# A change to a kernel

A Trainium2 kernel in raw Bass. Each change is traced through the code before it is run; then its result is given, and at the end why.

## The inputs

From the reference program:

~~~python
D_MODEL = 1024
BATCH = 1
SEQ = 256
DEPTH = 1
A_HEADS = 8
A_HEAD_DIM = 64
A_WIDTH = A_HEADS * A_HEAD_DIM
MOBA_BLOCK = 256
MOBA_TOPK = 3
MOBA_QCHUNK = 32
ROPE_THETA = 10000.0
B_HEADS = 4
B_HEAD_DIM = 128
B_WIDTH = B_HEADS * B_HEAD_DIM
MLSTM_CHUNK = 64
CONV_WIDTH = 4
D_FF = ((8 * D_MODEL + 3 * 256 - 1) // (3 * 256)) * 256
NORM_EPS = 1e-6
IN_SIZES = [A_WIDTH, A_WIDTH, A_WIDTH,
            2 * B_WIDTH,
            B_WIDTH, B_WIDTH,
            B_HEADS, B_HEADS,
            D_MODEL, D_MODEL]
IN_WIDTH = sum(IN_SIZES)
IN_SPLITS = [int(s) for s in np.cumsum(IN_SIZES)[:-1]]
DEPTH_2 = 2
CHUNK = 64
HEAD_DIM = 64
N_SELF_HEADS = 12
N_DIFF_HEADS = 6
N_MEM_HEADS = 4
N_MEM = 256
SELF_WIDTH = N_SELF_HEADS * HEAD_DIM
MEM_WIDTH = N_MEM_HEADS * HEAD_DIM
IN_WIDTH_2 = 3 * SELF_WIDTH + MEM_WIDTH
LEFT_CHUNKS = 8
BAND = (LEFT_CHUNKS + 1) * CHUNK
REL_CLIP = 128
N_REL = 2 * REL_CLIP + 1
Q_BLOCK = 128
D_FF_2 = 2816
EPS = 1e-6
NEG_INF = -1e30
N_MIXERS = 2
def setup_inputs(seed=0):
    out = dict(first_inputs(seed))
    for name, value in second_inputs(seed + 1).items():
        if name != "x":
            out[name + "_2"] = value
    return out
def setup_inputs(seed=0):
    import zlib
    import numpy as np
    out = dict(_drawn_inputs(seed))
    spreads = {}
    factors = {'norm_mix_g': 3.149,
     'b_igate': 64.0,
     'mlstm_norm_g': 6.111,
     'norm_ffn_g': 3.304,
     'ffn1_norm_2': 4.41,
     'mix_norm_2': 3.773,
     'mem_norm_2': 8.0,
     'mem_q_norm_2': 8.0,
     'mem_k_norm_2': 8.0,
     'a_q_norm_2': 8.0,
     'a_k_norm_2': 8.0,
     'a_rel_bias_2': 4.225,
     'b_q_norm_2': 8.0,
     'b_k_norm_2': 7.133,
     'b_lambda_k1_2': 5.093,
     'b_lambda_k2_2': 5.672,
     'b_subln_2': 51.632,
     'ffn2_norm_2': 5.145}
    for name, (base, spread) in spreads.items():
        noise = np.random.default_rng([zlib.crc32(name.encode()), seed]).standard_normal(out[name].shape)
        drawn = base * np.exp(spread * noise) if base else spread * noise
        out[name] = __import__('jax').numpy.asarray(drawn.astype(out[name].dtype))
    for name, factor in factors.items():
        out[name] = (out[name] * factor).astype(out[name].dtype)
    return out
~~~

## The kernel

This version passes the check below. Parts that the changes do not touch are left out, as marked.

~~~python
import math
from contextlib import ExitStack
import numpy as np
import concourse.bass as bass
from concourse import mybir
F32 = mybir.dt.float32
F32R = mybir.dt.float32r
I32 = mybir.dt.int32
ACT = mybir.ActivationFunctionType
ALU = mybir.AluOpType
AX_X = mybir.AxisListType.X
P = 128
SEQ = 256
DM = 1024
RT = SEQ // P
KC = DM // P
EPS = 1e-6
MASKED = -1e30
AH, AD = 8, 64
BH, BD = 4, 128
CONV = 4
FF = 2816
SH, MH, HD = 12, 4, 64
DH = SH // 2
SW, MW = SH * HD, MH * HD
ZW = 3 * SW + MW
N_REL, REL_CLIP = 257, 128
LAM_INIT = 0.8 - 0.6 * math.exp(-0.3)
SCALE = HD ** -0.5
UW = 2048
STEPS = FF // 256
FF_UNITS = 3 * STEPS
QA, KA, VA, QKB, VB, OB, GA, GB = 0, 2, 4, 6, 10, 12, 14, 18
PROJ = 22
WO = [26, 108, 190]
FFU = [30, 63, 112, 145, 194]
MIXU = [96, 178]
MEMU = [106, 188]
N_UNITS = FFU[4] + FF_UNITS
assert WO[0] + 4 == FFU[0] and FFU[0] + FF_UNITS == FFU[1] and FFU[1] + FF_UNITS == MIXU[0]
assert MIXU[0] + 10 == MEMU[0] and MEMU[0] + 2 == WO[1] and WO[1] + 4 == FFU[2]
assert FFU[2] + FF_UNITS == FFU[3] and FFU[3] + FF_UNITS == MIXU[1] and WO[2] + 4 == FFU[4]
N_MIX, N_FFN, N_FIN, N_F1, N_M0, N_MEM0, N_F2, N_F3, N_M1, N_MEM1, N_F4 = range(11)
T_MIX, T_Y0, T_FFN, T_F1, T_M0, T_MEM0, T_Y1, T_F2, T_F3, T_M1, T_MEM1, T_Y2, T_F4 = range(13)
TURN_BANKS = {T_FFN: (2, 3, 6, 7)}
TURN_BANKS.update({T_M0: (0, 1, 4, 5), T_M1: (0, 1, 4, 5)})
TURN_BANKS.update({T_MEM0: (2, 3, 2, 3), T_MEM1: (2, 3, 2, 3), T_Y1: (0, 1, 2, 3), T_Y2: (0, 1, 2, 3)})
R_WO0, R_FF0, R_F1, R_WO1, R_F2, R_F3, R_WO2, R_F4 = range(8)
def place(n, r):
    if n in (N_FIN, N_F1):
        return 2 * N_FIN + 2 * r + n - N_FIN
    return 2 * n + r
ITEMS = [("A", rt, a, -1) for rt in range(RT) for a in range(AH // 2)]
ITEMS += [("M", rt, a, -1) for rt in range(RT) for a in range(BH // 2)]
for _layer, _kind in enumerate("RD"):
    ITEMS += [(_kind, rt, a, _layer) for rt in range(RT) for a in range(SH // 2)]
    ITEMS += [("X", rt, a, _layer) for rt in range(RT) for a in range(MH // 2)]
def s_bank(i):
    L = ITEMS[i][3]
    return 4 if L < 0 else 2 if i - IT0[L] in (13, 15) else 0
AHEAD = [(1, 11), (3, 12), (6, 13), (8, 14)]
IT0 = [12, 28]
N_IT = 16
SOFT = np.cumsum([k != "M" for k, *_ in ITEMS]).tolist()
DIFF = np.cumsum([k == "D" for k, *_ in ITEMS]).tolist()
STREAM0 = {"mix0": 22, "mem0": 32, "mix1": 34, "mem1": 44}
C_ID, C_MA, C_TRI, C_ONE, C_COS, C_SIN, C_MB, C_INV = 0, 128, 384, 512, 640, 768, 896, 1152
C_W = 1184
def shape_constants():
    c = np.zeros((P, C_W), np.float32)
    i = np.arange(P)
    c[:, C_ID:C_ID + P] = np.eye(P)
    c[:, C_MA + P:C_MA + 2 * P] = np.where(i[None, :] > i[:, None], MASKED, 0.0)
    c[:, C_TRI:C_TRI + P] = i[:, None] <= i[None, :]
    c[:, C_ONE:C_ONE + P] = 1.0
    half = AD // 2
    inv = np.float32(10000.0) ** (-np.arange(half, dtype=np.float32) / np.float32(half))
    for rt in range(RT):
        ang = ((rt * P + i).astype(np.float32)[:, None] * inv[None, :]).astype(np.float64)
        c[:, C_COS + rt * AD:C_COS + rt * AD + AD] = np.concatenate([np.cos(ang)] * 2, 1)
        c[:, C_SIN + rt * AD:C_SIN + rt * AD + AD] = np.concatenate([-np.sin(ang), np.sin(ang)], 1)
    c[0:64, C_MB + P + 64:C_MB + 2 * P] = MASKED
    c[:, C_INV:C_INV + 32] = np.float32(1.0) / (
        np.float32(10000.0) ** (np.arange(0, HD, 2, dtype=np.float32) / np.float32(HD)))
    return c
def build(nc, t, out):
    TWO_PI = 2 * math.pi
# ... lines 88 to 90 left out
    ROUND = 12582912.0
    PI_LIM = 3.1415925
    with ExitStack() as ctx:
        def sb(name, shape, dt=F32):
            return ctx.enter_context(nc.sbuf_tensor(name, shape, dt))
        def sem(name):
            return ctx.enter_context(nc.semaphore(name))
# ... lines 98 to 139 left out
        with nc.sbuf_tensor("first", [P, 2048], F32) as first, nc.sbuf_tensor("turned_a", [P, 2, 4, SEQ], F32R) as turned_a:
            qT, kT = turned_a[:, 0, :, :], turned_a[:, 1, :, :]
        heads_t = sb("heads_t", [P, 16, SEQ], F32R)
        ps = ctx.enter_context(nc.psum_tensor("ps", [P, 8, 512], F32))
        relx = nc.dram_tensor("relx", [SH, 512], F32).ap()
        def region(off, *shape, of=None):
            n = int(np.prod(shape))
            v = (of or work)[:, off:off + n]
            if len(shape) == 2:
                v = v.rearrange("p (a b) -> p a b", b=shape[1])
            if len(shape) == 3:
                v = v.rearrange("p (a b c) -> p a b c", b=shape[1], c=shape[2])
            return v
# ... lines 153 to 162 left out
        lamv = region(8408, 4, HD)
        z2 = region(0, RT, ZW)
        kv = region(5120, RT, 512)
        toep = region(6144, SH, SEQ)
        rt1 = region(6144, 512)
# ... lines 168 to 171 left out
        qk_lo = (heads_t[:, 12:16, :].rearrange("p (a b) c -> p a (b c)", a=2), hhi[:, :, :], hlo[:, :, :])
        qmT, kmT, qm_lo, km_lo = xhi[:, 0:2, :], xhi[:, 2:4, :], xlo[:, 0:2, :], xlo[:, 2:4, :]
        sil = pr[:, 0, :]
        hid = sc[:, 0, :]
# ... lines 176 to 185 left out
        sq_done, rstd_ready, xn_ready, pool_ms = sem("sq_done"), sem("rstd_ready"), sem("xn_ready"), sem("pool_ms")
        tr_ps, xhi_done, xlo_done = sem("tr_ps"), sem("xhi_done"), sem("xlo_done")
        acc_ready, res_done = sem("acc_ready"), sem("res_done")
        silu_done, h_mul, h_hi, h_ready = sem("silu_done"), sem("h_mul"), sem("h_hi"), sem("h_ready")
        stream_evac = sem("stream_evac")
        wif_hi, wif_lo = sem("wif_hi"), sem("wif_lo")
        gate_ps, gate_act, gate_dve = sem("gate_ps"), sem("gate_act"), sem("gate_dve")
# ... lines 193 to 200 left out
        zn_ready, y_ready = sem("zn_ready"), sem("y_ready")
# ... lines 202 to 207 left out
        N_CONST = 21
        def across(v):
            return bass.AP(tensor=v.tensor, offset=v.offset, ap=[[0, P]] + [list(x) for x in v.ap])
        block = ctx.enter_context(nc.Block())
        @block.sync
        def _(sp):
            def fill(u, slot, src, a):
                if not isinstance(u, int) or u >= 3:
                    sp.wait_ge(lo_done, u - 2)
                sp.dma_start(raw[:, slot, :].rearrange("p (a b) -> p a b", a=a), src)\
                    .then_inc(raw_full[slot], 16)
            def cols(w, k0, nk, c0, n):
                return w.rearrange("(k p) n -> p k n", p=P)[:, k0:k0 + nk, bass.ds(c0, n)]
            def rows(w, k0):
                return w.rearrange("(j c p) n -> p j (c n)", p=P, c=2)[:, bass.ds(k0, 1), :]
            def down(w, j):
                return w.rearrange("(j c p) n -> p j c n", p=P, c=2)[:, bass.ds(j, 1), :, :]\
                    .rearrange("p j c n -> p (j c) n")
            def wide(u, w, c0):
                for k in range(2):
                    fill(u + k, (u + k) % 3, cols(w, 4 * k, 4, c0, 512), 4)
            def ffn(u0, gate, g0, up, p0, dn):
                def gate_up(u, slot, j):
                    fill(u, slot, cols(gate, 0, KC, g0 + 256 * j, 256), KC)
                    fill(u + 1, (slot + 1) % 3, cols(up, 0, KC, p0 + 256 * j, 256), KC)
# ... lines 233 to 282 left out
            def load(dst, src):
                pool.dma_start(dst, src).then_inc(const_full, 16)
# ... lines 285 to 287 left out
            def load_gain(n):
                if n >= 2:
                    pool.wait_ge(xn_ready, 2 * place(n - 2, 1) + 2)
                pool.dma_start(gain[:, n % 2, :], across(norm_gain[n])).then_inc(gain_full[n % 2], 16)
            def norm(*ns):
                for c in [place(n, r) for r in range(RT) for n in ns]:
                    pool.wait_ge(sq_done, 2 * c + 2)
                    pool.tensor_scalar(ms[:, c:c + 1], ss[:, 2 * c:2 * c + 1], ss[:, 2 * c + 1:2 * c + 2], EPS,
                                       ALU.add, ALU.add)\
                        .then_inc(pool_ms, 1)
                    pool.wait_ge(pool_ms, c + 1)
                    pool.tensor_tensor(rstd[:, c:c + 1], ms[:, c:c + 1], mhalf[:, :], ALU.pow)\
                        .then_inc(rstd_ready, 1)
            def head_norm(e, n, size):
                pool.wait_ge(hss_ready, e + 1)
                pool.tensor_scalar(hms[:, e % 4, 0:n], hss[:, e % 4, 0:n], 1.0 / size, EPS, ALU.mult, ALU.add)\
                    .then_inc(hms_done, 1)
                pool.wait_ge(hms_done, e + 1)
                pool.tensor_tensor(hrs[:, e % 4, 0:n], hms[:, e % 4, 0:n], mhalf[:, :].to_broadcast([P, n]),
                                   ALU.pow).then_inc(hrs_ready, 1)
# ... lines 308 to 364 left out
        def _(act):
            def hi(u, slot, half=None):
                if half != 1:
                    act.wait_ge(raw_full[slot], 16 * (u // 3 + 1))
                    if u >= 3:
                        act.wait_ge(unit_used, u - 2)
                v = slice(0, UW) if half is None else slice(1024 * half, 1024 * half + 1024)
                ins = act.activation(whi[:, slot, v], raw[:, slot, v], ACT.Copy)
                if half != 0:
                    ins.then_inc(hi_done, 1)
            def hi_at(i, c):
                act.wait_ge(raw_full[c % 3], i * 32 + 16 * (c // 3 + 1))
                act.wait_ge(unit_used, i * 6 + (c - 2))
                act.activation(whi[:, c % 3, :], raw[:, c % 3, :], ACT.Copy).then_inc(hi_done, 1)
            def square(n, src, r, ready=None, junk=None):
                for h in range(2):
                    if ready:
                        act.wait_ge(ready[0], ready[1] + h + 1)
                    c = 2 * place(n, r) + h
                    v = slice(512 * h, 512 * h + 512)
                    act.activation(xn[:, r, v] if junk is None else junk[:, h, :], src[:, r, v], ACT.Square, scale=DM ** -0.5,
                                   accum_out=ss[:, c:c + 1]).then_inc(sq_done, 1)
            def turned(T, parts=range(4)):
                for b in parts:
                    act.wait_ge(tr_ps, 4 * T + b + 1)
                    bank = TURN_BANKS.get(T, range(4))[b]
                    act.activation(xhi[:, 2 * b:2 * b + 2, :].rearrange("p a b -> p (a b)"), ps[:, bank, :], ACT.Copy)\
                        .then_inc(xhi_done, 1)
            def head_square(e, src, n):
                if e >= 2:
                    act.wait_ge(hss_ready, e - 1)
                act.activation(sq[:, e % 2, 0:n], src, ACT.Square).then_inc(hsq_ready, 1)
# ... lines 397 to 409 left out
            def evac_pT(i):
                kind, r, a, L = ITEMS[i]
                n = (1 if kind == "D" else 2) * (2 if kind == "X" else r + 1) * P
                bank = 6 if L < 0 else 4 + i % 2
                act.wait_ge(pT_ready, i + 1)
                if i >= 2:
                    act.wait_ge(pv_ready, i - 1)
                act.activation(pT[:, i % 2, 0:n], ps[:, bank, 0:n], ACT.Copy).then_inc(pT_evac, 1)
            def ffn(f, u0, follow):
                j0 = STEPS * f
                def silu(J, u, bank):
                    act.wait_ge(unit_used, u)
                    if not isinstance(J, int) or J > 0:
                        act.wait_ge(h_mul, J)
                    act.activation(sil, ps[:, bank, :], ACT.Silu).then_inc(silu_done, 1)
# ... lines 425 to 458 left out
            def evac(n, dst, func=ACT.Copy):
                act.activation(dst, ps[:, n % 4, :], func).then_inc(stream_evac, 1)
            for u in range(PROJ):
                hi(u + 3, u % 3)
# ... lines 463 to 510 left out
                if u in (18, 20):
                    r = (u - 18) // 2
                    act.wait_ge(mh_ready, r + 1)
                    head_square(r, xn[:, r, 512:1024], 512)
            turned(T_Y0)
            for m in range(2):
                hi(PROJ + 3 + 2 * m, (PROJ + 3 + 2 * m) % 3)
# ... lines 518 to 522 left out
            def two(u):
                for c in (u, u + 1):
                    hi(c, c % 3)
            two(WO[0] + 3)
            for r in range(RT):
                square(N_FFN, res, r, (res_done, 4 * R_WO0 + 2 * r))
            turned(T_FFN)
            two(FFU[0] + 1)
            act.wait_ge(const_full, 16 * N_CONST)
# ... lines 532 to 535 left out
            for L in range(2):
                turned(T_F1 + 5 * L)
                two(FFU[1 + 2 * L] + 1)
                ffn(1 + 2 * L, FFU[1 + 2 * L], 2)
                u = MIXU[L]
                for r in range(RT):
                    square(N_M0 + 4 * L, res, r, (res_done, 4 * (R_F1 + 3 * L) + 2 * r))
                turned(T_M0 + 5 * L)
                two(u + 1)
                eb, tb, sb0, i0 = 2 + 10 * L, 8 * L, STREAM0[f"mix{L}"], IT0[L]
                def heads(tt, bank, dst, g):
                    act.wait_ge(tr_heads, tb + tt + 1)
                    act.activation(dst.rearrange("p a b -> p (a b)"), ps[:, bank, :], ACT.Copy,
                                   scale=1.0 if g is None else colg[:, g:g + 1]).then_inc(heads_hi, 1)
                def rows(s):
                    act.wait_ge(unit_used, u + 2 * s + 2)
                    for r in range(RT):
                        bank = (2 * s + 2 + r) % 4 if s < 5 else 2 + r
                        if s < 3:
                            head_square(eb + 2 * s + r, ps[:, bank, :], 512)
                        if s == 4:
                            head_square(eb + 6 + r, ps[:, bank, 256:512], MW)
                        if s == 5:
                            head_square(eb + 8 + r, ps[:, bank, 0:MW], MW)
                        dst = z2[:, r, 512 * s:512 * s + 512] if s < 5 else kv[:, r, :]
                        act.activation(dst, ps[:, bank, :], ACT.Copy).then_inc(stream_evac, 1)
                for m in range(8):
                    s = m // 2
                    if m < 7:
                        hi(u + m + 3, (u + m) % 3)
                    if m == 2:
                        act.wait_ge(mem_full, 16 * (L + 1))
                        for r in range(RT):
                            square(N_MEM0 + 4 * L, xn, r, junk=(pr, sc)[r])
                    if m % 2:
                        rows(s)
                        if 1 <= s <= 3:
                            for b in range(2):
                                tt = 2 * (s - 1) + b
                                heads(tt, 4 + tt % 4, qkT[:, 2 * tt:2 * tt + 2, :],
                                      (0 if tt < 3 else 1) if L == 0 else None)
                hi(u + 10, (u + 10) % 3)
                for k in range(N_IT + 3):
                    if 2 <= k < N_IT + 2:
                        evac_pT(i0 + k - 2)
                    if k == 2:
                        rows(4)
                    if k in (3, 4):
                        turned(T_MEM0 + 5 * L, range(2 * (k - 3), 2 * (k - 3) + 2))
                    if k == 8:
                        rows(5)
                    if k == 11:
                        heads(6, 3, qmT, 2 + 2 * L)
                        heads(7, 2, kmT, 3 + 2 * L)
                    for k0, c in AHEAD:
                        if k in (k0, k0 + 1):
                            hi(u + c, (u + c) % 3, k - k0)
                    if k < N_IT:
                        exps(i0 + k)
                    if L == 1 and k in (12, 14):
                        r = (k - 12) // 2
                        act.wait_ge(o_copied, 4 + r)
                        act.wait_ge(hss_ready, 22 + r)
                        act.activation(sq[:, :, :].rearrange("p a b -> p (a b)")[:, 0:SW], xn[:, r, 0:SW],
                                       ACT.Square).then_inc(hsq_ready, 1)
                turned(T_Y1 + 5 * L)
                two(WO[1 + L] + 3)
                for r in range(RT):
                    square(N_F2 + 4 * L, res, r, (res_done, 4 * (R_WO1 + 3 * L) + 2 * r))
                turned(T_F2 + 5 * L)
                two(FFU[2 + 2 * L] + 1)
                if L == 0:
                    ffn(2, FFU[2], 2)
                    for r in range(RT):
# ... lines 610 to 613 left out
        def _(dve):
            count = [0]
            def link(ins):
                count[0] += 1
                ins.then_inc(dve_chain, 1)
                dve.wait_ge(dve_chain, count[0])
            def lo(u, half=None):
                if half != 1:
                    dve.wait_ge(hi_done, u + 1)
                v = slice(0, UW) if half is None else slice(1024 * half, 1024 * half + 1024)
                ins = dve.tensor_tensor(wlo[:, u % 3, v], raw[:, u % 3, v], whi[:, u % 3, v], ALU.subtract)
                if half != 0:
                    ins.then_inc(lo_done, 1)
            def lo_at(i, c):
                dve.wait_ge(hi_done, i * 6 + (c + 1))
                dve.tensor_tensor(wlo[:, c % 3, :], raw[:, c % 3, :], whi[:, c % 3, :], ALU.subtract)\
                    .then_inc(lo_done, 1)
            def scaled(n, src, dst, r):
                c = place(n, r)
                dve.wait_ge(rstd_ready, c + 1)
                if r == 0:
                    dve.wait_ge(gain_full[n % 2], 16 * (n // 2 + 1))
                for h in range(2):
                    v = slice(512 * h, 512 * h + 512)
                    dve.scalar_tensor_tensor(out=dst[:, r, v], in0=src[:, r, v], scalar=rstd[:, c:c + 1],
                                             in1=gain[:, n % 2, v], op0=ALU.mult, op1=ALU.mult)\
                        .then_inc(xn_ready, 1)
            def turned(T, parts=range(4)):
                for b in parts:
                    dve.wait_ge(xhi_done, 4 * T + b + 1)
                    v = slice(2 * b, 2 * b + 2)
                    bank = TURN_BANKS.get(T, range(4))[b]
                    dve.tensor_tensor(xlo[:, v, :].rearrange("p a b -> p (a b)"), ps[:, bank, :],
                                      xhi[:, v, :].rearrange("p a b -> p (a b)"), ALU.subtract)\
                        .then_inc(xlo_done, 1)
            def head_sum(e, n, size, width=None):
                dve.wait_ge(hsq_ready, e + 1)
                src = sq[:, e % 2, 0:n * size] if width is None else sq[:, :, :].rearrange("p a b -> p (a b)")[:, 0:width]
                dve.tensor_reduce(hss[:, e % 4, 0:n], src.rearrange("p (h d) -> p h d", d=size), AX_X, ALU.add)\
                    .then_inc(hss_ready, 1)
            def head_rstd(e, n, size):
                dve.wait_ge(hrs_ready, e + 1)
                return hrs[:, e % 4, 0:n].unsqueeze(2).to_broadcast([P, n, size])
            def residual(idx, u_last, factor, r, banks=(4, 6)):
                for h in range(2):
                    if (r, h) < (1, 1):
                        dve.wait_ge(acc_ready, 3 * idx + 2 * r + h + 1)
                    else:
                        dve.wait_ge(unit_used, u_last + 1)
                    v = slice(512 * h, 512 * h + 512)
                    dve.scalar_tensor_tensor(out=res[:, r, v], in0=ps[:, banks[r] + h, :], scalar=factor,
                                             in1=res[:, r, v], op0=ALU.mult, op1=ALU.add).then_inc(res_done, 1)
            def rotate(v, h, cos, sin, t1, t2):
                n = h * HD
                v3 = v.rearrange("p (h d) -> p h d", d=HD)
                swapped = v.rearrange("p (h two d) -> p h two d", two=2, d=HD // 2)[:, :, ::-1, :]
                s4 = sin.rearrange("p (two d) -> p two d", two=2).unsqueeze(1).to_broadcast([P, h, 2, HD // 2])
                dve.tensor_tensor(t1[:, 0:n].rearrange("p (h d) -> p h d", d=HD), v3,
                                  cos.unsqueeze(1).to_broadcast([P, h, HD]), ALU.mult)
                link(dve.tensor_tensor(t2[:, 0:n].rearrange("p (h two d) -> p h two d", two=2, d=HD // 2),
                                       swapped, s4, ALU.mult))
                return dve.tensor_tensor(v, t1[:, 0:n], t2[:, 0:n], ALU.add)
            def scores(i):
                kind, r, a, L = ITEMS[i]
                nk = SEQ if kind == "X" else P * (r + 1)
                bank = s_bank(i)
                s = ps[:, bank:bank + 2, 0:nk]
                col = slice(2 * i, 2 * i + 2)
                dve.wait_ge(sc_ready, i + 1)
                if kind == "M":
                    off = P if r else 0
                    if i == 8:
                        dve.wait_ge(lw_exp, 1)
                    for e in range(2):
                        h = 2 * a + e
                        v = lw[:, h, off:off + nk]
                        ins = dve.tensor_tensor_reduce(out=v, in0=ps[:, bank + e, 0:nk], in1=v, scale=BD ** -0.5,
                                                       scalar=0.0, op0=ALU.mult, op1=ALU.add,
                                                       accum_out=small[:, 64 + 4 * r + h:65 + 4 * r + h])
                    ins.then_inc(sc_read, 1)
                    return
                if kind == "X":
                    link(dve.tensor_reduce(nmax[:, col], s, AX_X, ALU.max, negate=True))
                    dve.tensor_scalar(nmax[:, col], nmax[:, col], SCALE, None, ALU.mult).then_inc(sc_read, 1)
                    return
                if kind == "R":
                    mask = toep[:, 2 * a:2 * a + 2, ::-1][:, :, SEQ - nk:SEQ]
                else:
                    c = (C_MA if kind == "A" else C_MB) + SEQ - nk
                    mask = cst[:, c:c + nk].unsqueeze(1).to_broadcast([P, 2, nk])
                dst = sc[:, i % 2, :].rearrange("p (e k) -> p e k", e=2)[:, :, 0:nk]
                if i >= 2:
                    dve.wait_ge(p_ready, SOFT[i - 2])
                link(dve.scalar_tensor_tensor(out=dst, in0=s, scalar=SCALE, in1=mask, op0=ALU.mult, op1=ALU.add))
                dve.tensor_reduce(nmax[:, col], dst, AX_X, ALU.max, negate=True).then_inc(sc_read, 1)
            def combine(i):
                kind, r, a, L = ITEMS[i]
                if kind != "D":
                    return
                nk = P * (r + 1)
                dve.wait_ge(p_ready, SOFT[i])
                link(dve.reciprocal(cf[:, 0:2], sums[:, 2 * i:2 * i + 2]))
                link(dve.tensor_scalar(cf[:, 2:3], cf[:, 1:2], lam[:, 4:5], None, ALU.mult))
                dve.wait_ge(pT_ready, i - 1)
                c = comb[:, i % 2, 0:nk]
                link(dve.tensor_scalar(c, pr[:, i % 2, 0:nk], cf[:, 0:1], None, ALU.mult))
                dve.scalar_tensor_tensor(out=c, in0=pr[:, i % 2, 256:256 + nk], scalar=cf[:, 2:3], in1=c,
                                         op0=ALU.mult, op1=ALU.add).then_inc(comb_ready, 1)
            def ffn(f, u0, follow):
                j0 = STEPS * f
                def hidden(J, u, bank):
                    dve.wait_ge(silu_done, J + 1)
                    dve.wait_ge(unit_used, u)
                    if not isinstance(J, int) or J > 0:
                        dve.wait_ge(h_ready, J)
                    dve.tensor_tensor(hid, sil, ps[:, bank + 1, :], ALU.mult).then_inc(h_mul, 1)
                def split(J, par):
                    dve.wait_ge(h_mul, J + 1)
                    dve.tensor_copy(hhi[:, par, :], hid).then_inc(h_hi, 1)
                    dve.wait_ge(h_hi, J + 1)
                    dve.tensor_tensor(hlo[:, par, :], hid, hhi[:, par, :], ALU.subtract).then_inc(h_ready, 1)
# ... lines 735 to 779 left out
            def rh(c):
                return small[:, c:c + 8].rearrange("p (r h) -> p r h", r=RT)
# ... lines 782 to 784 left out
            def conv(j):
                x = cin[:, j, :]
                o = qkb[:, j, :]
                link(dve.tensor_scalar(o, x, cw[:, 24 + j:25 + j], None, ALU.mult))
                for d in range(1, CONV):
                    c = 8 * (CONV - 1 - d) + j
                    ins = dve.scalar_tensor_tensor(out=o[:, d:SEQ], in0=x[:, 0:SEQ - d], scalar=cw[:, c:c + 1],
                                                   in1=o[:, d:SEQ], op0=ALU.mult, op1=ALU.add)
                    if d < CONV - 1:
                        link(ins)
                ins.then_inc(conv_ready, 1)
            for u in range(PROJ):
# ... lines 797 to 827 left out
                if u in (1, 3):
                    s = (u - 1) // 2
                    dve.wait_ge(stream_evac, 2 * s + 2)
                    for r in range(RT):
                        rotate(z1[:, r, s, :], AH, cst[:, C_COS + AD * r:C_COS + AD * r + AD],
# ... lines 833 to 885 left out
                if u >= 7:
# ... lines 887 to 889 left out
                    if 2 <= k < 6:
                        dve.wait_ge(stream_evac, 6 + k - 1)
                        conv(2 * (k - 2))
                        conv(2 * (k - 2) + 1)
# ... lines 894 to 902 left out
                    if k in (11, 13):
# ... lines 904 to 915 left out
                        dve.wait_ge(mh_ready, r + 1)
                        head_sum(r, BH, BD)
                        dve.wait_ge(ob_ready, 1)
                        link(dve.tensor_tensor(y3, y3, head_rstd(r, BH, BD), ALU.mult))
                        link(dve.tensor_tensor(y, y, gml[:, :], ALU.mult))
                        dve.tensor_tensor(y, y, z1[:, r, 4, :], ALU.mult).then_inc(y_ready, 1)
            turned(T_Y0)
            def merge(b):
                v = slice(2 * b, 2 * b + 2)
                flat = lambda s: s[:, v, :].rearrange("p a b -> p (a b)")
                if b >= 2:
                    dve.wait_ge(merged_lo, b - 1)
                dve.tensor_tensor(sc[:, b % 2, :], ps[:, 4 + b, :], flat(sga), ALU.mult)
                link(dve.tensor_tensor(pr[:, b % 2, :], ps[:, b, :], flat(sgb), ALU.mult))
                dve.tensor_tensor(sc[:, b % 2, :], sc[:, b % 2, :], pr[:, b % 2, :], ALU.add)\
                    .then_inc(merged_sum, 1)
            def merged_rest(b):
                v = slice(2 * b, 2 * b + 2)
                flat = lambda s: s[:, v, :].rearrange("p a b -> p (a b)")
                dve.wait_ge(merged_hi, b + 1)
                h, l = (hhi[:, b, :], hlo[:, b, :]) if b < 2 else (flat(xhi), flat(xlo))
                dve.tensor_tensor(l, sc[:, b % 2, :], h, ALU.subtract).then_inc(merged_lo, 1)
            for m in range(2):
                lo(PROJ + 3 + 2 * m)
                lo(PROJ + 4 + 2 * m)
                dve.wait_ge(unit_used, PROJ + 2 * m + 2)
                merge(2 * m)
# ... lines 943 to 945 left out
            def two(u):
                lo(u)
                lo(u + 1)
            two(WO[0] + 3)
            for r in range(RT):
                residual(R_WO0, WO[0] + 3, 1.0, r, (4, 0))
                scaled(N_FFN, res, xn, r)
            turned(T_FFN)
            two(FFU[0] + 1)
            ffn(0, FFU[0], 2)
# ... lines 956 to 959 left out
            for L in range(2):
                turned(T_F1 + 5 * L)
                two(FFU[1 + 2 * L] + 1)
                ffn(1 + 2 * L, FFU[1 + 2 * L], 2)
                u = MIXU[L]
                for r in range(RT):
                    residual(R_F1 + 3 * L, FFU[1 + 2 * L] + 32, 0.5, r)
                    scaled(N_M0 + 4 * L, res, xn, r)
                turned(T_M0 + 5 * L)
                two(u + 1)
                eb, tb, i0 = 2 + 10 * L, 8 * L, IT0[L]
                def heads_rest(tt, bank, dst, src, g):
                    dve.wait_ge(heads_hi, tb + tt + 1)
                    dve.scalar_tensor_tensor(out=dst, in0=ps[:, bank, :].rearrange("p (a b) -> p a b", b=SEQ),
                                             scalar=1.0 if g is None else colg[:, g:g + 1], in1=src,
                                             op0=ALU.mult, op1=ALU.subtract).then_inc(heads_lo, 1)
                def head_scale(e, v, n, copied):
                    dve.wait_ge(stream_evac, STREAM0[f"mix{L}"] + copied)
                    v3 = v.rearrange("p (h d) -> p h d", d=HD)
                    return dve.tensor_tensor(v3, v3, head_rstd(e, n, HD), ALU.mult)
                def differential_norm(r):
                    dve.wait_ge(o_copied, 4 + r)
                    y3 = xn[:, r, 0:SW].rearrange("p (h d) -> p h d", d=2 * HD)
                    link(dve.tensor_tensor(y3, y3, head_rstd(22 + r, DH, 2 * HD), ALU.mult))
                    dve.tensor_tensor(y3, y3, gsub[:, :].unsqueeze(1).to_broadcast([P, DH, 2 * HD]), ALU.mult)\
                        .then_inc(y_ready, 1)
                for m in range(8):
                    if m < 7:
                        lo(u + m + 3)
                    s = m // 2
                    if m == 3:
                        for r in range(RT):
                            scaled(N_MEM0 + 4 * L, xn, xn, r)
                    if m in (4, 6):
                        for tt in (m - 4, m - 3):
                            heads_rest(tt, 4 + tt % 4,
                                       qk_lo[tt // 2][:, tt % 2, :].rearrange("p (a b) -> p a b", b=SEQ),
                                       qkT[:, 2 * tt:2 * tt + 2, :], (0 if tt < 3 else 1) if L == 0 else None)
                    if m % 2 and s < 3:
                        for r in range(RT):
                            head_sum(eb + 2 * s + r, 8, HD)
                        for r in range(RT):
                            v = z2[:, r, 512 * s:512 * s + 512]
                            ins = head_scale(eb + 2 * s + r, v, 8, 2 * s + r + 1)
                            if L == 1:
                                link(ins)
                                parts = [[(0, 512, ropeq)], [(0, 256, ropeq), (256, 512, ropek)],
                                         [(0, 512, ropek)]][s]
                                for a, b, table in parts:
                                    ins = rotate(v[:, a:b], (b - a) // HD, table[:, 0, r, :], table[:, 1, r, :],
                                                 rt1[:, a:b], rt2[:, a:b])
                            ins.then_inc(zn_ready, 1)
                for tt in (4, 5):
                    heads_rest(tt, tt, qk_lo[2][:, tt % 2, :].rearrange("p (a b) -> p a b", b=SEQ),
                               qkT[:, 2 * tt:2 * tt + 2, :], 1 if L == 0 else None)
                lo(u + 10)
                if L == 0:
                    dve.wait_ge(toep_ready, 1)
                for k in range(N_IT + 3):
                    if k < N_IT:
                        scores(i0 + k)
                    if 1 <= k <= N_IT:
                        combine(i0 + k - 1)
                    if k in (3, 4):
                        turned(T_MEM0 + 5 * L, range(2 * (k - 3), 2 * (k - 3) + 2))
                    if k in (3, 8):
                        for r in range(RT):
                            head_sum(eb + (6 if k == 3 else 8) + r, MH, HD)
                    if k == 5:
                        for r in range(RT):
                            head_scale(eb + 6 + r, z2[:, r, 3 * SW:ZW], MH, 9 + r).then_inc(zn_ready, 1)
                    if k == 9:
                        for r in range(RT):
                            head_scale(eb + 8 + r, kv[:, r, 0:MW], MH, 11 + r).then_inc(zn_ready, 1)
                    if k == 11:
                        heads_rest(6, 3, qm_lo, qmT, 2 + 2 * L)
                        heads_rest(7, 2, km_lo, kmT, 3 + 2 * L)
                    for k0, c in AHEAD:
                        if k - 1 in (k0, k0 + 1):
                            lo(u + c, k - 1 - k0)
                    if k in (8, 14):
                        r = (k - 8) // 6
                        i = i0 + 6 * r
                        o = ps[:, 6:8, :].rearrange("p a b -> p (a b)")[:, 0:SW]
                        if L == 0:
                            dve.wait_ge(p_ready, SOFT[i + 5])
                            link(dve.reciprocal(rec[:, 16:28], sums[:, 2 * i:2 * i + 12]))
                            dve.wait_ge(pv_ready, i + 6)
                            dve.tensor_tensor(xn[:, r, 0:SW].rearrange("p (h d) -> p h d", d=HD),
                                              o.rearrange("p (h d) -> p h d", d=HD),
                                              rec[:, 16:28].unsqueeze(2).to_broadcast([P, SH, HD]), ALU.mult)\
                                .then_inc(o_copied, 1)
                        else:
                            dve.wait_ge(pv_ready, i + 6)
                            dve.tensor_copy(xn[:, r, 0:SW], o).then_inc(o_copied, 1)
                    if L == 1 and k in (12, 15):
                        head_sum(22 + (k - 12) // 3, DH, 2 * HD, SW)
                    if L == 1 and k in (13, 16):
                        differential_norm((k - 13) // 3)
                i = i0 + 12
                dve.wait_ge(p_ready, SOFT[i + 3])
                link(dve.reciprocal(rec[:, 28:36], sums[:, 2 * i:2 * i + 8]))
                dve.wait_ge(pv_ready, i + 4)
                dve.tensor_tensor(xn[:, :, SW:DM].rearrange("p r (h d) -> p r h d", d=HD),
                                  ps[:, 6, :].rearrange("p (r h d) -> p r h d", r=RT, d=HD),
                                  rec[:, 28:36].rearrange("p (r h) -> p r h", r=RT).unsqueeze(3)
                                  .to_broadcast([P, RT, MH, HD]), ALU.mult).then_inc(o_copied, 1)
                turned(T_Y1 + 5 * L)
                two(WO[1 + L] + 3)
                for r in range(RT):
                    residual(R_WO1 + 3 * L, WO[1 + L] + 3, 1.0, r)
                    scaled(N_F2 + 4 * L, res, xn, r)
                turned(T_F2 + 5 * L)
                two(FFU[2 + 2 * L] + 1)
                if L == 0:
                    ffn(2, FFU[2], 2)
                    for r in range(RT):
                        residual(R_F2, FFU[2] + 32, 0.5, r)
                        scaled(N_F3, res, xn, r)
                else:
# ... lines 1080 to 1083 left out
        def _(pe):
            def three(o, stat, mov, start, stop):
                pe.matmul(o, stat[0], mov[0], start=start, stop=False)
                pe.matmul(o, stat[0], mov[1], start=False, stop=False)
                return pe.matmul(o, stat[1], mov[0], start=False, stop=stop)
            def w(slot, a, n):
                return whi[:, slot, a:a + n], wlo[:, slot, a:a + n]
            def x(k, a=0, n=SEQ):
                return xhi[:, k, a:a + n], xlo[:, k, a:a + n]
# ... lines 1093 to 1105 left out
            def narrow(u, slot, bank, T=None):
                pe.wait_ge(lo_done, u + 1)
                for n in range(2):
                    for k in range(KC):
                        if T is not None and n == 0 and k % 2 == 0:
                            pe.wait_ge(xlo_done, 4 * T + k // 2 + 1)
                        ins = three(ps[:, bank, 256 * n:256 * n + 256], w(slot, 256 * k + P * n, P), x(k),
                                    k == 0, k == KC - 1)
                ins.then_inc(unit_used, 1)
            def wide(u, half, banks, T=None, free=None):
# ... lines 1116 to 1119 left out
                for r in range(RT):
                    if free and half == 0 and free[r]:
                        pe.wait_ge(*free[r])
                    for k in range(4):
                        if u == 0 and r == 0 and k == 2:
                            pe.wait_ge(lo_done, 1)
                        if T is not None and r == 0 and k % 2 == 0:
                            pe.wait_ge(xlo_done, 4 * T + (4 * half + k) // 2 + 1)
                        ins = three(ps[:, banks[r], :], x(4 * half + k, P * r, P), w(u % 3, 512 * k, 512),
                                    half == 0 and k == 0, half == 1 and k == 3)
                ins.then_inc(unit_used, 1)
            def wide_part(u, half, r, bank, free):
                if r == 0:
                    pe.wait_ge(lo_done, u + 1)
                if free:
                    pe.wait_ge(*free)
                for k in range(4):
                    ins = three(ps[:, bank, :], x(4 * half + k, P * r, P), w(u % 3, 512 * k, 512),
                                half == 0 and k == 0, half == 1 and k == 3)
                if r == RT - 1:
                    ins.then_inc(unit_used, 1)
            def down(u, slot, banks, first, left):
                pe.wait_ge(lo_done, u + 1)
                for r in range(RT):
                    for c in range(2):
                        for n in range(2):
                            ins = three(ps[:, banks[r] + n, :], left(c, r), w(slot, 1024 * c + 512 * n, 512),
                                        first and c == 0, False)
                ins.then_inc(unit_used, 1)
# ... lines 1149 to 1162 left out
            def hidden(par):
                return lambda c, r: (hhi[:, par, 256 * c + P * r:256 * c + P * r + P],
                                     hlo[:, par, 256 * c + P * r:256 * c + P * r + P])
            def ffn(f, u0, T):
                j0 = STEPS * f
                def gate_up(J, u, slot, par, T=None, wait=True):
                    if wait:
                        pe.wait_ge(silu_done, J - 1)
                    narrow(u, slot, 2 * par, T)
                    if wait:
                        pe.wait_ge(h_mul, J - 1)
                    narrow(u + 1, (slot + 1) % 3, 2 * par + 1)
                def down_step(J, u, slot, par, first=False):
                    pe.wait_ge(h_ready, J + 1)
                    down(u, slot, (4, 6), first, hidden(par))
# ... lines 1178 to 1264 left out
            turn(T_MIX, xn, N_MIX)
            pe.wait_ge(xlo_done, 4 * T_MIX + 4)
            tiles = 0
            for u in range(PROJ):
# ... lines 1269 to 1314 left out
                if u >= 7:
# ... lines 1316 to 1320 left out
                    if 2 <= k <= 13:
                        item_pv(k - 2)
            pe.wait_ge(stream_evac, 22)
            turn(T_Y0, xn, y=(y_ready, 0))
            for m in range(4):
                u = PROJ + m
                pe.wait_ge(lo_done, u + 1)
                for n in range(4):
                    bank = 4 - 4 * (m % 2) + 2 * (m // 2) + n // 2
                    for k in range(4):
                        kk = k + 4 * (m % 2)
                        if n == 0 and k % 2 == 0:
                            pe.wait_ge(xlo_done, 4 * T_Y0 + kk // 2 + 1)
                        ins = three(ps[:, bank, 256 * (n % 2):256 * (n % 2) + 256], w(u % 3, 512 * k + P * n, P), x(kk),
                                    k == 0, k == 3)
                ins.then_inc(unit_used, 1)
            def merged(m):
                def left(c, r):
                    k = 2 * m + c
                    if m < 2:
                        a = 256 * c + P * r
                        return hhi[:, m, a:a + P], hlo[:, m, a:a + P]
                    return x(k, P * r, P)
                return left
# ... lines 1345 to 1349 left out
            def out_product(L):
                def left(m):
                    return lambda c, r: x(2 * m + c, P * r, P)
                ready = [(xlo_done, 4 * (T_Y1 + 5 * L) + m + 1) for m in range(4)]
                for m in range(2):
                    pe.wait_ge(*ready[m])
                    down(WO[1 + L] + m, (WO[1 + L] + m) % 3, (4, 6), m == 0, left(m))
                last_two(WO[1 + L] + 2, (4, 6), (left(2), left(3)), ready[2:])
            ffn(0, FFU[0], T_FFN)
            for L in range(2):
                T = T_F1 + 5 * L
                turn(T, xn, N_F1 if L == 0 else N_F3)
                ffn(1 + 2 * L, FFU[1 + 2 * L], T)
                T = T_M0 + 5 * L
                turn(T, xn, N_M0 if L == 0 else N_M1)
                u, base, tb, zb, i0 = MIXU[L], STREAM0[f"mix{L}"], 8 * L, 10 * L, IT0[L]
                def turn_heads(tt, bank, src, c0, ready):
                    pe.wait_ge(zn_ready, ready)
                    if 4 <= tt < 6:
                        pe.wait_ge(heads_lo, tb + tt - 3)
                    for c in range(2):
                        for r in range(RT):
                            a = 256 * c + P * r
                            ins = pe.transpose(ps[:, bank, a:a + P], src[:, r, c0 + P * c:c0 + P * c + P], ident)
                    ins.then_inc(tr_heads, 1)
                def turn_part(T, b, src):
                    for c in (2 * b, 2 * b + 1):
                        for r in range(RT):
                            a = 256 * (c % 2) + P * r
                            ins = pe.transpose(ps[:, TURN_BANKS[T][b], a:a + P], src[:, r, P * c:P * c + P], ident)
                    ins.then_inc(tr_ps, 1)
                for s in range(4):
                    free = [(stream_evac, base + 2 * s + r - 3) if 2 * s + r >= 4 else None for r in range(RT)]
                    for half in range(2):
                        wide(u + 2 * s + half, half, ((2 * s + 2) % 4, (2 * s + 3) % 4), T if s == 0 else None, free)
                    if s == 3:
                        wide_part(u + 8, 0, 0, 2, (stream_evac, base + 5))
                    if s >= 1:
                        for b in range(2):
                            tt = 2 * (s - 1) + b
                            turn_heads(tt, 4 + tt % 4, z2, 256 * tt, zb + 2 * s)
                wide_part(u + 8, 0, 1, 3, (stream_evac, base + 6))
                T = T_MEM0 + 5 * L
                for k in range(N_IT + 3):
                    if k == 0:
                        pe.wait_ge(heads_lo, tb + 6)
                    if k < 2:
                        pe.wait_ge(stream_evac, base + 7 + k)
                    if k == 12:
                        pe.wait_ge(heads_lo, tb + 8)
                    if k < N_IT:
                        item_scores(i0 + k)
                    if 2 <= k < N_IT + 2:
                        item_turn(i0 + k - 2)
                    if k >= 3:
                        item_pv(i0 + k - 3)
                    if k < 2:
                        wide_part(u + 9, 1, k, 2 + k, None)
                    if k == 2:
                        for b in range(2):
                            pe.wait_ge(xn_ready, 2 * place(N_MEM0 + 4 * L, 1) + 2)
                            pe.wait_ge(stream_evac, base + 9 + b)
                            turn_part(T, b, xn)
                    if k == 3:
                        for b in (2, 3):
                            pe.wait_ge(xlo_done, 4 * T + b - 1)
                            turn_part(T, b, xn)
                    if 4 <= k < 8:
                        r = (k - 4) % 2
                        wide_part(MEMU[L] + (k - 4) // 2, (k - 4) // 2, r, 2 + r, (xlo_done, 4 * T + min(k - 1, 4)))
                    if k == 10:
                        turn_heads(6, 3, z2, 3 * SW, zb + 8)
                        turn_heads(7, 2, kv, 0, zb + 10)
                    if k >= 17:
                        pe.wait_ge(*((y_ready, 4) if L else (o_copied, 3 * L + 2)))
                        pe.wait_ge(stream_evac, base + 12)
                        turn_part(T + 1, k - 17, xn)
                turn_part(T + 1, 2, xn)
                pe.wait_ge(o_copied, 3 * L + 3)
                turn_part(T + 1, 3, xn)
                out_product(L)
                T = T_F2 + 5 * L
                turn(T, xn, N_F2 if L == 0 else N_F4)
                ffn(2 + 2 * L, FFU[2 + 2 * L], T)
_INS = ["x", "norm_mix_g", "w_in", "conv_w", "b_igate", "b_fgate", "mlstm_norm_g", "w_proj_a", "w_proj_b", "w_out",
        "norm_ffn_g", "w_gate_up", "w_down", "norm_final_g", "mem_2", "positions_2", "ffn1_norm_2", "ffn1_w_gate_2",
        "ffn1_w_up_2", "ffn1_w_down_2", "mix_norm_2", "mem_norm_2", "w_in_2", "w_mem_kv_2", "mem_q_norm_2",
        "mem_k_norm_2", "w_out_2", "a_q_norm_2", "a_k_norm_2", "a_rel_bias_2", "b_q_norm_2", "b_k_norm_2",
        "b_lambda_q1_2", "b_lambda_k1_2", "b_lambda_q2_2", "b_lambda_k2_2", "b_subln_2", "ffn2_norm_2",
        "ffn2_w_gate_2", "ffn2_w_up_2", "ffn2_w_down_2"]
def kernel(**inputs):
    import concourse.bacc as bacc
    from concourse.bass_utils import run_bass_kernel_spmd
    nc = bacc.Bacc("TRN2", target_bir_lowering=False, num_devices=1)
    arrays, aps = {}, {}
    given = {name: inputs[name] for name in _INS}
    given["consts"] = shape_constants()
    for name, a in given.items():
        a = np.ascontiguousarray(a)
        arrays[f"in_{name}"] = a
        aps[name] = nc.dram_tensor(f"in_{name}", a.shape, mybir.dt.from_np(a.dtype), kind="ExternalInput").ap()
    out = nc.dram_tensor("out", (1, SEQ, DM), F32, kind="ExternalOutput").ap()
# ... lines 1452 to 1455 left out
~~~

## The check

Each version is built for the chip and then run in the instruction-level simulator with its race detector on. The run must end, and the outputs must be finite and agree with the reference within bounds. A version can fail by a data race, a semaphore race, a deadlock, NaN or inf, wrong values, a read of memory that it has not written, or a refusal by the build. The simulator fills memory that was never written with NaN and refuses most reads of bytes that still belong to an earlier tile.

## Change 1, to the kernel above

~~~diff
--- before.py
+++ after.py
@@ -58,7 +58,8 @@
 def s_bank(i):
     L = ITEMS[i][3]
     return 4 if L < 0 else 2 if i - IT0[L] in (13, 15) else 0
-AHEAD = [(1, 11), (3, 12), (6, 13), (8, 14)]
+AHEAD = [(1, 11), (3, 12), (7, 13), (9, 14)]
+MEM_AT = [4, 6, 7, 8]
 IT0 = [12, 28]
 N_IT = 16
 SOFT = np.cumsum([k != "M" for k, *_ in ITEMS]).tolist()
@@ -582,7 +583,7 @@
                         rows(4)
                     if k in (3, 4):
                         turned(T_MEM0 + 5 * L, range(2 * (k - 3), 2 * (k - 3) + 2))
-                    if k == 8:
+                    if k == 9:
                         rows(5)
                     if k == 11:
                         heads(6, 3, qmT, 2 + 2 * L)
@@ -1020,23 +1021,6 @@
                         scores(i0 + k)
                     if 1 <= k <= N_IT:
                         combine(i0 + k - 1)
-                    if k in (3, 4):
-                        turned(T_MEM0 + 5 * L, range(2 * (k - 3), 2 * (k - 3) + 2))
-                    if k in (3, 8):
-                        for r in range(RT):
-                            head_sum(eb + (6 if k == 3 else 8) + r, MH, HD)
-                    if k == 5:
-                        for r in range(RT):
-                            head_scale(eb + 6 + r, z2[:, r, 3 * SW:ZW], MH, 9 + r).then_inc(zn_ready, 1)
-                    if k == 9:
-                        for r in range(RT):
-                            head_scale(eb + 8 + r, kv[:, r, 0:MW], MH, 11 + r).then_inc(zn_ready, 1)
-                    if k == 11:
-                        heads_rest(6, 3, qm_lo, qmT, 2 + 2 * L)
-                        heads_rest(7, 2, km_lo, kmT, 3 + 2 * L)
-                    for k0, c in AHEAD:
-                        if k - 1 in (k0, k0 + 1):
-                            lo(u + c, k - 1 - k0)
                     if k in (8, 14):
                         r = (k - 8) // 6
                         i = i0 + 6 * r
@@ -1052,6 +1036,23 @@
                         else:
                             dve.wait_ge(pv_ready, i + 6)
                             dve.tensor_copy(xn[:, r, 0:SW], o).then_inc(o_copied, 1)
+                    if k in (3, 4):
+                        turned(T_MEM0 + 5 * L, range(2 * (k - 3), 2 * (k - 3) + 2))
+                    if k in (3, 9):
+                        for r in range(RT):
+                            head_sum(eb + (6 if k == 3 else 8) + r, MH, HD)
+                    if k == 5:
+                        for r in range(RT):
+                            head_scale(eb + 6 + r, z2[:, r, 3 * SW:ZW], MH, 9 + r).then_inc(zn_ready, 1)
+                    if k == 10:
+                        for r in range(RT):
+                            head_scale(eb + 8 + r, kv[:, r, 0:MW], MH, 11 + r).then_inc(zn_ready, 1)
+                    if k == 11:
+                        heads_rest(6, 3, qm_lo, qmT, 2 + 2 * L)
+                        heads_rest(7, 2, km_lo, kmT, 3 + 2 * L)
+                    for k0, c in AHEAD:
+                        if k - 1 in (k0, k0 + 1):
+                            lo(u + c, k - 1 - k0)
                     if L == 1 and k in (12, 15):
                         head_sum(22 + (k - 12) // 3, DH, 2 * HD, SW)
                     if L == 1 and k in (13, 16):
@@ -1414,10 +1415,11 @@
                         for b in (2, 3):
                             pe.wait_ge(xlo_done, 4 * T + b - 1)
                             turn_part(T, b, xn)
-                    if 4 <= k < 8:
-                        r = (k - 4) % 2
-                        wide_part(MEMU[L] + (k - 4) // 2, (k - 4) // 2, r, 2 + r, (xlo_done, 4 * T + min(k - 1, 4)))
+                    if k in MEM_AT:
+                        n = MEM_AT.index(k)
+                        wide_part(MEMU[L] + n // 2, n // 2, n % 2, 2 + n % 2, (xlo_done, 4 * T + min(n + 3, 4)))
                     if k == 10:
+                        pe.wait_ge(stream_evac, base + 12)
                         turn_heads(6, 3, z2, 3 * SW, zb + 8)
                         turn_heads(7, 2, kv, 0, zb + 10)
                     if k >= 17:
~~~

### Trace

1. Hunks in order.
   - `AHEAD` moves unit c=13 from 6 to 7 and c=14 from 8 to 9. The new list `MEM_AT = [4, 6, 7, 8]` is added. Touched: `whi`, `wlo`, `hi_done`, `lo_done`.
   - ACT: `rows(5)` moves from k=8 to k=9 (banks 2 and 3, `kv`, `sq`, `stream_evac`).
   - DVE: the block from `turned(T_MEM0...)` through the `lo` loop moves below the `o` copy. The second `head_sum` goes from k=8 to 9 and the second `head_scale` from k=9 to 10.
   - PE: the four `wide_part` calls move from k=4..7 to 4, 6, 7, 8. At k=10 a wait on `stream_evac, base + 12` is added.

2. Weight slots (`AHEAD`). With u = `MIXU[L]`, `MEMU[L]` = u+10. `hi` waits `unit_used, u - 2` of its own unit.
   - Unit u+13 takes the slot of u+10. It now runs at ACT k=7 and 8 and waits `unit_used` u+11, so u+10 must be finished. PE finishes u+10 at k=6 (n=1, `r == RT - 1`).
   - Unit u+14 waits u+12, meaning u+11 finished, which is PE k=8. ACT asks at k=9.
   - Could either wait point at later PE work that needs this ACT step? Both point at an earlier k, so no cycle starts here.
   - The first units are unchanged: u+11 needs u+8 (used before the loop), and u+12 needs u+9 (PE k=1).

3. DVE side of the same units. `if k - 1 in (k0, k0 + 1)` gives `lo(u+13)` at k=8, 9 and `lo(u+14)` at k=10, 11.
   - Half 0 waits `hi_done` u+14, which ACT gives after half 1 at its k=8. ACT k=8 first runs `evac_pT(i0+6)`, which needs PE's turn of item 6 at PE k=8.
   - DVE has already finished `scores` for items 7 and 8 and `combine` for item 7 by then. For layer 1, the combined item 6 came at DVE k=7.
   - `wlo` of slot (u+13)%3 is overwritten only after `hi_done`, and the `hi` stood behind `unit_used` u+11, so PE's reads of u+10 precede it.

4. Does the moved `o` copy stall DVE ahead of something PE needs? At k=8 it waits `pv_ready, i + 6`, the product of item 5, issued at PE k=8 (`item_pv(i0 + k - 3)`).
   - That product needs the pT copy of item 5, made at ACT k=7.
   - ACT k=7 needs `unit_used` u+11 from PE k=6, and the turn of item 5 from PE k=7. Neither needs DVE past its k=7.
   - PE k=8 then reaches `wide_part` n=3, which waits `xlo_done` 4T+4, set at DVE k=4.
   - The chain runs downhill. The bodies of `item_scores`, `item_turn`, `item_pv` and `exps` are left out, so waits inside them are not traced.

5. The copy writes `xn[:, r, 0:SW]`. PE turns `xn` for the memory rows at k=2 and 3, before the product of item 5 in its order. The Trainium skill's TensorE page says matmuls start and complete in program order, so `pv_ready` covers those reads. At k=14 none of the moved statements fire, so the order there is unaltered.

6. PE `MEM_AT`, n = 0..3:
   - k=4: unit u+10, half 0, r=0, bank 2, `xlo_done` 4T+3.
   - k=6: u+10, r=1, bank 3, 4T+4.
   - k=7: u+11, half 1, r=0, bank 2, 4T+4.
   - k=8: u+11, r=1, bank 3, 4T+4.
   
   The old values min(k-1, 4) for k=4..7 were 3, 4, 4, 4, the same. Part 2 of the turn sits in bank 2 and part 3 in bank 3 (`(2, 3, 2, 3)`), so each bank is read out before its `start`. `lo_done` u+11 is met before the loop and u+12 at DVE k=3.

7. Is the longer open group in bank 2 (k=4 to 7) or the shifted one in bank 3 (k=6 to 8) disturbed? The skill's PSUM page states that a second `first_mm` in the same bank and quadrant clears the bits. Meanwhile `s_bank` gives 0 and 1 for these items, and `evac_pT` reads banks 4 and 5. The products lie in 6 and 7, where `o` reads them. Items 13 and 15, the ones using bank 2, come at k=13 and 15. The groups stand alone.

8. ACT `rows(5)` at k=9 waits `unit_used` u+12, reached at PE k=8, so no bank 2 or 3 is read while written. `head_square(eb+8)` waits `hss_ready` eb+7 and `eb+9` waits eb+8, both given by DVE's k=3 sums. `kv` covers 5120..6143 of `work` and `toep` starts at 6144, so the later write meets no mask.

9. DVE k=9 `head_sum(eb+8+r)` waits `hsq_ready` from ACT k=9. Before `rows(5)`, ACT runs `evac_pT(i0+7)`, needing PE's turn at k=9. PE k=9 needs at most DVE's scores and combination of k=8 and the `o` copy of k=8, which frees banks 6 and 7. All precede the wait.

10. DVE k=10 scales `kv` behind `hrs_ready` and `stream_evac` base+11 and base+12, then raises `zn_ready`. PE k=10 waits zb+8, then zb+10. DVE places the scaling before `lo(u+14, 0)`. That `lo` waits for ACT k=10, whose `evac_pT(i0+8)` needs PE's turn of item 8, issued ahead of the `turn_heads` waits. No loop closes.

11. The added wait: `rows` adds two per s, so base+12 is exactly the end of `rows(5)`, at ACT k=9. For L=0 this is 22+12 = 34 = `STREAM0["mix1"]`. Without it `turn_heads(6, 3, ...)` would ask only zb+8, which says nothing about bank 3; with it, both banks are evacuated before the transposes. The squares read those banks earlier on ACT, a strict FIFO per the TensorE page.

12. Tail: `heads` at ACT k=11 overwrites `xhi` chunks 0..3 after `tr_heads`, so after PE's k=8 reads of them. `heads_rest` at DVE k=11 gives `heads_lo` tb+8, which PE wants at k=12, before item 13 writes bank 2. In layer 1, ACT at k=12 rewrites `sq` behind `hss_ready` 22, which is `head_sum(21)` at DVE k=9.

13. Names: `n` in the `k` loop of the PE body is rebound only inside that branch, and the printed helpers bind their own `n`. `r` in the DVE body is rebound by each later `for r`. `MEM_AT.index(k)` is plain Python on an int.

14. No fault is found. The riskiest access is the transpose into bank 3 at k=10 after the later `rows(5)`, closed by `pe.wait_ge(stream_evac, base + 12)`. The residual risk is a wait inside the omitted helpers. The forecast is a pass.

Verdict before the run: it passes the check (chance of passing: 88 in 100).

### Result

The version passed the check.

## Why change 1 passed

A near version failed with a data race:

~~~text
PsumBankConflict: PSUM bank conflict (core 0): PE WRITE(ps) and the earlier Activation READ(ps) both use PSUM bank 3, partitions 0-31, and nothing orders them: the earlier instruction is Activation instruction #320 and engine PE is only synchronized with Activation instructions through #316.
Prior Instruction I-1509 : ACT Activation out=[dt.float32@work_set+5632:[[10752, 128], [1, 512]]] in=[dt.float32@ps_set+1536:[[4096, 128], [1, 512]], 0, 1, 0] func=ActivationFunctionType.Copy  update:S[stream_evac]++1
[cut]
~~~

From that version to this one:

~~~diff
--- before.py
+++ after.py
@@ -60,5 +60,5 @@
     return 4 if L < 0 else 2 if i - IT0[L] in (13, 15) else 0
 AHEAD = [(1, 11), (3, 12), (7, 13), (9, 14)]
-MEM_AT = [4, 5, 7, 8]
+MEM_AT = [4, 6, 7, 8]
 IT0 = [12, 28]
 N_IT = 16
@@ -1420,4 +1420,5 @@
                         wide_part(MEMU[L] + n // 2, n // 2, n % 2, 2 + n % 2, (xlo_done, 4 * T + min(n + 3, 4)))
                     if k == 10:
+                        pe.wait_ge(stream_evac, base + 12)
                         turn_heads(6, 3, z2, 3 * SW, zb + 8)
                         turn_heads(7, 2, kv, 0, zb + 10)
~~~

The riskiest place is PSUM bank 3 at k=10. ACT's `rows(5)` now runs at k=9 and reads banks 2 and 3 into `kv`; PE then writes bank 3 with `turn_heads(6, 3, z2, 3 * SW, zb + 8)`.

The wait inside that helper does not order the two. `zn_ready` reaches zb+8 after six increments for s=0..2 and two from DVE's k=5 `head_scale`, which concerns `z2`, not `kv`. The added `pe.wait_ge(stream_evac, base + 12)` does order them: `rows` increments twice for each of s=0..5, so base+12 is the last copy of `rows(5)`.

The near version lacked that wait. Its other difference, 5 for 6 in `MEM_AT`, moves only an earlier bank 3 write, which `rows(5)` already waits for through `unit_used`. Its message names the pair's read: `ps_set+1536` is bank 3, and `work_set+5632` is 5120+512, `kv` for r=1. The unnamed PE write is likely this transpose: PE was synchronized only through Activation #316, and the read is #320.

In the starting kernel `rows(5)` stood at k=8, before `exps(i0 + 8)`. PE's k=10 `item_turn(i0 + 8)` comes before the transposes and likely waited for that item; the bodies are left out.

The rule that unordered PE and ACT accesses to one bank and quadrant collide comes from the message and the PSUM skill page. The chip was not run.

The trace in hindsight. The forecast was right. Step 11 decided it: it counted `stream_evac` to base+12, found that zb+8 "says nothing about bank 3", and named the missing order that the near version's message reports. Step 14 named the same access as the riskiest. One detail of step 12 is false: PE's k=8 reads are of `xhi` chunks 4..7, since `wide_part` there has half 1 and reads `x(4 * half + k, ...)`; chunks 0..3 are last read at k=6. The order that step 12 claims still holds, because k=6 also precedes `tr_heads`.

Steps 4 and 9 rest partly on the left-out `item_scores`, `item_turn`, `item_pv` and `exps`; step 4 says so, while step 9 bounds PE k=9's needs without printed lines. The pass settles in the simulator the deadlock doubts of steps 3, 4, 9 and 10 and the residual doubt about omitted helpers in step 14.

To carry over. When a PSUM evacuation moves to a later trip of a pipelined loop, recount what the next writer of that bank waits for: a semaphore for another buffer may have sufficed only because a later instruction of the reading engine was awaited as well.
